# Hybrid attention block: rope order, depthwise convolution on one accumulator, evacuation engine choice and interleaving of the taps with attention C

A Trainium2 kernel in Tile, reviewed for correctness before it was run.

## The reference

~~~python
import math
import jax, jax.numpy as jnp
from jax import lax
import numpy as np
D_MODEL = 1024
BATCH = 1
SEQ = 512
DEPTH = 2
GRID_W = 64
CTX_LEN = 256
HEAD_DIM = 64
N_GROUPS = 4
GROUP_W = D_MODEL // N_GROUPS
A_HEADS = GROUP_W // HEAD_DIM
A_KV_HEADS = A_HEADS // 2
A_WINDOW = 128
BLK = 128
CONV_CH = GROUP_W
CONV_K = 31
C_HEADS = GROUP_W // HEAD_DIM
C_QK_DIM = HEAD_DIM // 2
C_V_DIM = HEAD_DIM
D_HEADS = GROUP_W // HEAD_DIM
NA_KH = 8
NA_KW = 16
FFN_HIDDEN = -(-8 * D_MODEL // (3 * 256)) * 256
PROJ_SIZES = (A_HEADS * HEAD_DIM, A_KV_HEADS * HEAD_DIM, A_KV_HEADS * HEAD_DIM,
              2 * CONV_CH,
              C_HEADS * 2 * C_QK_DIM, C_HEADS * 2 * C_QK_DIM, C_HEADS * C_V_DIM,
              D_HEADS * HEAD_DIM, D_HEADS * HEAD_DIM, D_HEADS * HEAD_DIM)
IN_WIDTH = sum(PROJ_SIZES)
SPLIT_IDX = tuple(int(v) for v in np.cumsum(PROJ_SIZES)[:-1])
MIX_WIDTH = A_HEADS * HEAD_DIM + CONV_CH + C_HEADS * C_V_DIM + D_HEADS * HEAD_DIM
ROPE_BASE = 10000.0
EPS = 1e-6
NEG_INF = -1e30
kernel_name = "hybrid_parallel_groups_dit_block"
def rmsnorm(x, g):
    xf = x.astype(jnp.float32)
    r = lax.rsqrt(jnp.mean(xf * xf, axis=-1, keepdims=True) + EPS)
    return (xf * r).astype(x.dtype) * g
def layernorm(x, g, b):
    xf = x.astype(jnp.float32)
    mu = jnp.mean(xf, axis=-1, keepdims=True)
    var = jnp.mean(jnp.square(xf - mu), axis=-1, keepdims=True)
    return ((xf - mu) * lax.rsqrt(var + EPS)).astype(x.dtype) * g + b
def modulate(h, shift, scale):
    return h * (1 + scale) + shift
def axial_rope(n_tok, dim):
    t = jnp.arange(n_tok)
    row = (t // GRID_W).astype(jnp.float32)
    col = (t % GRID_W).astype(jnp.float32)
    nf = dim // 4
    inv = ROPE_BASE ** (-jnp.arange(nf, dtype=jnp.float32) / nf)
    ang = jnp.concatenate([row[:, None] * inv, col[:, None] * inv], axis=-1)
    return jnp.cos(ang), jnp.sin(ang)
def apply_rope(x, cos, sin):
    half = x.shape[-1] // 2
    shape = (1, x.shape[1]) + (1,) * (x.ndim - 3) + (half,)
    cs = cos.reshape(shape).astype(x.dtype)
    sn = sin.reshape(shape).astype(x.dtype)
    x1, x2 = x[..., :half], x[..., half:]
    return jnp.concatenate([x1 * cs - x2 * sn, x1 * sn + x2 * cs], axis=-1)
def project(h, w_in):
    b, n = h.shape[:2]
    qa, ka, va, ub, qc, kc, vc, qd, kd, vd = jnp.split(h @ w_in, SPLIT_IDX, axis=-1)
    return (qa.reshape(b, n, A_HEADS, HEAD_DIM), ka.reshape(b, n, A_KV_HEADS, HEAD_DIM),
            va.reshape(b, n, A_KV_HEADS, HEAD_DIM), ub,
            qc.reshape(b, n, C_HEADS, 2, C_QK_DIM), kc.reshape(b, n, C_HEADS, 2, C_QK_DIM),
            vc.reshape(b, n, C_HEADS, C_V_DIM),
            qd.reshape(b, n, D_HEADS, HEAD_DIM), kd.reshape(b, n, D_HEADS, HEAD_DIM),
            vd.reshape(b, n, D_HEADS, HEAD_DIM))
def ctx_attn(q, k, v, sink=None):
    b, l, h, d = q.shape
    g = k.shape[2]
    r = h // g
    qg = q.reshape(b, l, g, r, d)
    s = jnp.einsum('blgrd,bmgd->bgrlm', qg, k).astype(jnp.float32) * (d ** -0.5)
    if sink is not None:
        s_sink = jnp.broadcast_to(sink.astype(jnp.float32).reshape(1, g, r, 1, 1), s.shape[:-1] + (1,))
        s = jnp.concatenate([s, s_sink], axis=-1)
    p = jax.nn.softmax(s, axis=-1)[..., :l].astype(v.dtype)
    return jnp.einsum('bgrlm,bmgd->blgrd', p, v).reshape(b, l, h * d)
def window_gqa(q, k, v, kc, vc, sink):
    b, s_len, h, d = q.shape
    g = k.shape[2]
    r = h // g
    nb = s_len // BLK
    qb = q.reshape(b, nb, BLK, g, r, d)
    def band(t):
        tp = jnp.pad(t, ((0, 0), (BLK, BLK), (0, 0), (0, 0))).reshape(b, nb + 2, BLK, g, d)
        return jnp.concatenate([tp[:, :-2], tp[:, 1:-1], tp[:, 2:]], axis=2)
    kb, vb = band(k), band(v)
    scale = d ** -0.5
    s_loc = jnp.einsum('bnqgrd,bnkgd->bgrnqk', qb, kb).astype(jnp.float32) * scale
    s_ctx = jnp.einsum('bnqgrd,blgd->bgrnql', qb, kc).astype(jnp.float32) * scale
    blocks = jnp.arange(nb)[:, None, None] * BLK
    qpos = blocks + jnp.arange(BLK)[None, :, None]
    kpos = blocks + jnp.arange(3 * BLK)[None, None, :] - BLK
    valid = (jnp.abs(qpos - kpos) <= A_WINDOW) & (kpos >= 0) & (kpos < s_len)
    s_loc = jnp.where(valid, s_loc, NEG_INF)
    s_sink = jnp.broadcast_to(sink.astype(jnp.float32).reshape(1, g, r, 1, 1, 1), s_ctx.shape[:-1] + (1,))
    p = jax.nn.softmax(jnp.concatenate([s_loc, s_ctx, s_sink], axis=-1), axis=-1).astype(v.dtype)
    nk = 3 * BLK
    l = kc.shape[1]
    out = (jnp.einsum('bgrnqk,bnkgd->bnqgrd', p[..., :nk], vb)
           + jnp.einsum('bgrnql,blgd->bnqgrd', p[..., nk:nk + l], vc))
    return out.reshape(b, s_len, h * d)
def conformer_conv(u, w_dw, b_dw, ln_g, ln_b):
    a, gate = jnp.split(u, 2, axis=-1)
    h = a * jax.nn.sigmoid(gate)
    h = lax.conv_general_dilated(h, w_dw, window_strides=(1,),
                                 padding=((CONV_K // 2, CONV_K // 2),),
                                 dimension_numbers=('NWC', 'WIO', 'NWC'),
                                 feature_group_count=CONV_CH) + b_dw
    return jax.nn.silu(layernorm(h, ln_g, ln_b))
def diff_weights(q, k, v, lam):
    s = jnp.einsum('bqhmd,bkhmd->bhmqk', q, k).astype(jnp.float32) * (C_QK_DIM ** -0.5)
    p = jax.nn.softmax(s, axis=-1)
    w = (p[:, :, 0] - lam * p[:, :, 1]).astype(v.dtype)
    return jnp.einsum('bhqk,bkhd->bqhd', w, v)
def diff_out(o, subln_g, lambda_init):
    b, n, h, dv = o.shape
    return (rmsnorm(o, subln_g) * (1.0 - lambda_init)).reshape(b, n, h * dv)
def diff_attention_latent(q, k, v, kc, vc, lam):
    b, s_len = q.shape[:2]
    nb = s_len // BLK
    keys = jnp.concatenate([k, kc], axis=1)
    vals = jnp.concatenate([v, vc], axis=1)
    qb = jnp.moveaxis(q.reshape(b, nb, BLK, C_HEADS, 2, C_QK_DIM), 1, 0)
    o = lax.map(lambda qi: diff_weights(qi, keys, vals, lam), qb)
    return jnp.moveaxis(o, 0, 1).reshape(b, s_len, C_HEADS, C_V_DIM)
def neighbourhood_attn(q, k, v, kc, vc, rpb):
    b, s_len, h, d = q.shape
    rows = s_len // GRID_W
    kh = min(NA_KH, rows)
    qg = q.reshape(b, rows, GRID_W, h, d)
    kg = k.reshape(b, rows, GRID_W, h, d)
    vg = v.reshape(b, rows, GRID_W, h, d)
    r = jnp.arange(rows)
    rs = jnp.clip(r - kh // 2, 0, rows - kh)
    rows_idx = rs[:, None] + jnp.arange(kh)[None, :]
    kw_ = kg[:, rows_idx]
    vw_ = vg[:, rows_idx]
    cq = jnp.arange(GRID_W)
    cs = jnp.clip(cq - NA_KW // 2, 0, GRID_W - NA_KW)
    col_valid = (cq[None, :] >= cs[:, None]) & (cq[None, :] < cs[:, None] + NA_KW)
    dr = rows_idx - r[:, None] + (NA_KH - 1)
    dc = jnp.clip(cq[None, :] - cq[:, None], -(NA_KW - 1), NA_KW - 1) + (NA_KW - 1)
    bias = rpb.astype(jnp.float32)[:, dr[:, None, :, None], dc[None, :, None, :]]
    scale = d ** -0.5
    s_loc = jnp.einsum('brqhd,brkwhd->bhrqkw', qg, kw_).astype(jnp.float32) * scale + bias[None]
    s_loc = jnp.where(col_valid[:, None, :], s_loc, NEG_INF).reshape(b, h, rows, GRID_W, kh * GRID_W)
    s_ctx = jnp.einsum('brqhd,blhd->bhrql', qg, kc).astype(jnp.float32) * scale
    p = jax.nn.softmax(jnp.concatenate([s_loc, s_ctx], axis=-1), axis=-1).astype(v.dtype)
    nk = kh * GRID_W
    p_loc = p[..., :nk].reshape(b, h, rows, GRID_W, kh, GRID_W)
    out = (jnp.einsum('bhrqkw,brkwhd->brqhd', p_loc, vw_)
           + jnp.einsum('bhrql,blhd->brqhd', p[..., nk:], vc))
    return out.reshape(b, s_len, h * d)
def hybrid_mixer(hx, hc, w_in, w_out, sink, conv_w, conv_b, conv_ln_g, conv_ln_b,
                 lam, subln_g, lambda_init, rpb, rope_a, rope_c, ctx_out):
    qa, ka, va, ub, qc, kc, vc, qd, kd, vd = project(hx, w_in)
    qa_c, ka_c, va_c, ub_c, qc_c, kc_c, vc_c, qd_c, kd_c, vd_c = project(hc, w_in)
    qa, ka = apply_rope(qa, *rope_a), apply_rope(ka, *rope_a)
    qc, kc = apply_rope(qc, *rope_c), apply_rope(kc, *rope_c)
    y_a = window_gqa(qa, ka, va, ka_c, va_c, sink)
    y_b = conformer_conv(ub, conv_w, conv_b, conv_ln_g, conv_ln_b)
    y_c = diff_out(diff_attention_latent(qc, kc, vc, kc_c, vc_c, lam), subln_g, lambda_init)
    y_d = neighbourhood_attn(qd, kd, vd, kd_c, vd_c, rpb)
    yx = jnp.concatenate([y_a, y_b, y_c, y_d], axis=-1) @ w_out
    if not ctx_out:
        return yx, None
    yc_a = ctx_attn(qa_c, ka_c, va_c, sink)
    yc_b = conformer_conv(ub_c, conv_w, conv_b, conv_ln_g, conv_ln_b)
    yc_c = diff_out(diff_weights(qc_c, kc_c, vc_c, lam), subln_g, lambda_init)
    yc_d = ctx_attn(qd_c, kd_c, vd_c)
    yc = jnp.concatenate([yc_a, yc_b, yc_c, yc_d], axis=-1) @ w_out
    return yx, yc
def swiglu(h, w_gate, w_up, w_down):
    return (jax.nn.silu(h @ w_gate) * (h @ w_up)) @ w_down
def setup_inputs(seed: int = 0) -> dict:
    key = jax.random.key(seed)
    ks = jax.random.split(key, 25)
    nrm = lambda k, shape, s: jax.random.normal(k, shape, jnp.float32) * s
    D, F = D_MODEL, FFN_HIDDEN
    return {
        'x': nrm(ks[0], (BATCH, SEQ, D), 1.0),
        'c': nrm(ks[1], (BATCH, D), 1.0),
        'ctx': nrm(ks[2], (BATCH, CTX_LEN, D), 1.0),
        'c_ctx': nrm(ks[3], (D,), 1.0),
        'norm1_g': 1.0 + nrm(ks[4], (DEPTH, D), 0.1),
        'norm2_g': 1.0 + nrm(ks[5], (DEPTH, D), 0.1),
        'w_ada': nrm(ks[6], (DEPTH, D, 6 * D), 0.5 * D ** -0.5),
        'b_ada': nrm(ks[7], (DEPTH, 6 * D), 0.02),
        'w_in': nrm(ks[8], (DEPTH, D, IN_WIDTH), D ** -0.5),
        'w_out': nrm(ks[9], (DEPTH, MIX_WIDTH, D), MIX_WIDTH ** -0.5),
        'attn_sink': nrm(ks[10], (DEPTH, A_HEADS), 1.0),
        'conv_w': nrm(ks[11], (DEPTH, CONV_K, 1, CONV_CH), CONV_K ** -0.5),
        'conv_b': nrm(ks[12], (DEPTH, CONV_CH), 0.02),
        'conv_ln_g': 1.0 + nrm(ks[13], (DEPTH, CONV_CH), 0.1),
        'conv_ln_b': nrm(ks[14], (DEPTH, CONV_CH), 0.02),
        'diff_lq1': nrm(ks[15], (DEPTH, C_QK_DIM), 0.1),
        'diff_lk1': nrm(ks[16], (DEPTH, C_QK_DIM), 0.1),
        'diff_lq2': nrm(ks[17], (DEPTH, C_QK_DIM), 0.1),
        'diff_lk2': nrm(ks[18], (DEPTH, C_QK_DIM), 0.1),
        'diff_subln_g': 1.0 + nrm(ks[19], (DEPTH, C_V_DIM), 0.1),
        'na_rpb': nrm(ks[20], (DEPTH, D_HEADS, 2 * NA_KH - 1, 2 * NA_KW - 1), 0.1),
        'w_gate': nrm(ks[21], (DEPTH, D, F), D ** -0.5),
        'w_up': nrm(ks[22], (DEPTH, D, F), D ** -0.5),
        'w_down': nrm(ks[23], (DEPTH, F, D), F ** -0.5),
        'final_g': 1.0 + nrm(ks[24], (D,), 0.1),
    }
def reference(x, c, ctx, c_ctx, norm1_g, norm2_g, w_ada, b_ada, w_in, w_out, attn_sink,
              conv_w, conv_b, conv_ln_g, conv_ln_b, diff_lq1, diff_lk1, diff_lq2, diff_lk2,
              diff_subln_g, na_rpb, w_gate, w_up, w_down, final_g):
    s_len = x.shape[1]
    rope_a = axial_rope(s_len, HEAD_DIM)
    rope_c = axial_rope(s_len, C_QK_DIM)
    sc = jax.nn.silu(c)
    scc = jax.nn.silu(c_ctx)
    for l in range(DEPTH):
        ctx_needed = l < DEPTH - 1
        mx = sc @ w_ada[l] + b_ada[l]
        mc = scc @ w_ada[l] + b_ada[l]
        sh1, sc1, g1, sh2, sc2, g2 = jnp.split(mx[:, None, :], 6, axis=-1)
        csh1, csc1, cg1, csh2, csc2, cg2 = jnp.split(mc, 6, axis=-1)
        lambda_init = 0.8 - 0.6 * math.exp(-0.3 * l)
        lam = (jnp.exp(jnp.sum(diff_lq1[l].astype(jnp.float32) * diff_lk1[l].astype(jnp.float32)))
               - jnp.exp(jnp.sum(diff_lq2[l].astype(jnp.float32) * diff_lk2[l].astype(jnp.float32)))
               + lambda_init)
        hx = modulate(rmsnorm(x, norm1_g[l]), sh1, sc1)
        hc = modulate(rmsnorm(ctx, norm1_g[l]), csh1, csc1)
        yx, yc = hybrid_mixer(hx, hc, w_in[l], w_out[l], attn_sink[l], conv_w[l], conv_b[l],
                              conv_ln_g[l], conv_ln_b[l], lam, diff_subln_g[l], lambda_init,
                              na_rpb[l], rope_a, rope_c, ctx_needed)
        x = x + g1 * yx
        x = x + g2 * swiglu(modulate(rmsnorm(x, norm2_g[l]), sh2, sc2), w_gate[l], w_up[l], w_down[l])
        if ctx_needed:
            ctx = ctx + cg1 * yc
            ctx = ctx + cg2 * swiglu(modulate(rmsnorm(ctx, norm2_g[l]), csh2, csc2),
                                     w_gate[l], w_up[l], w_down[l])
    return rmsnorm(x, final_g)
_drawn_inputs = setup_inputs
def setup_inputs(seed=0):
    import zlib
    import numpy as np
    out = dict(_drawn_inputs(seed))
    spreads = {}
    factors = {'norm1_g': 2.672,
     'attn_sink': 64.0,
     'conv_b': 8.0,
     'conv_ln_g': 3.744,
     'conv_ln_b': 8.0,
     'diff_lq1': 8.0,
     'diff_lk1': 8.0,
     'diff_lq2': 8.0,
     'diff_lk2': 7.139,
     'diff_subln_g': 3.607,
     'na_rpb': 8.0}
    for name, (base, spread) in spreads.items():
        noise = np.random.default_rng([zlib.crc32(name.encode()), seed]).standard_normal(out[name].shape)
        drawn = base * np.exp(spread * noise) if base else spread * noise
        out[name] = __import__('jax').numpy.asarray(drawn.astype(out[name].dtype))
    for name, factor in factors.items():
        out[name] = (out[name] * factor).astype(out[name].dtype)
    return out
~~~

## The kernel before

This version passed the check below.

Parts that the change does not touch are left out, as marked.

~~~python
import math
import numpy as np
import concourse.bass as bass
import concourse.tile as tile
from concourse import mybir
F32 = mybir.dt.float32
F32R = mybir.dt.float32r
AF = mybir.ActivationFunctionType
ALU = mybir.AluOpType
AX = mybir.AxisListType
PSUM = bass.MemoryType.PSUM
DRAM = bass.MemoryType.DRAM
P = 128
D = 1024
NK = D // P
SEQ = 512
CTX = 256
NT = SEQ + CTX
DEPTH = 2
F = 2816
NF = F // P
GW = 64
EPS = 1e-6
BIG = 1e30
HUGE = 3e38
CTX0 = 528
HW_ = 784
CQ, CK, CV = 1024, 1280, 1536
DQ, DK, DV = 1792, 2048, 2304
UB = 512
QSC_AD = -0.125
QSC_C = -(32.0 ** -0.5)
CONV_K = 31
CONV_P = 20
PADC = 15
HPW = PADC + SEQ + PADC + CTX + PADC
ACW = SEQ + PADC + CTX
RPW = 96
C_CA, C_SA, C_CC, C_SC, C_END = 0, 512, 1024, 1536, 2048
def f32(ap):
    return ap.bitcast(F32)
class Hybrid:
    def __init__(self, tc, t, out):
        self.tc = tc
        self.nc = tc.nc
        self.t = t
        self.out = out
        self.n = 0
        self.need = None
    def pool(self, name, side="left", space=None):
# ... lines 51 to 58 left out
        return self.tc.alloc_tile_pool(**kw)
    def tl(self, pool, shape, tag, bufs=1, dt=F32):
        self.n += 1
        return pool.tile(list(shape), dt, tag=tag, name=f"{tag}_{self.n}", bufs=bufs)
    PSUM_TAGS = {
# ... lines 64 to 105 left out
    def split_tiles(self, pool=None, tag="w", bufs=3):
# ... lines 107 to 109 left out
        return hi, lo
    def split(self, hi, lo, src, scale=None, pool=False):
        nc = self.nc
        if scale is None:
# ... lines 114 to 119 left out
    def ahead(self, w, c0):
        self.pre[w.tensor.name, w.offset, c0] = self.w_unit(w, c0)
    def w_unit(self, w, c0, pool=False):
        got = self.pre.pop((w.tensor.name, w.offset, c0), None)
        if got:
# ... lines 125 to 130 left out
    def w_mixed(self, w, c0):
        raws = [self.load_raw(self.w_cols(w, c0)), self.load_raw(self.w_cols(w, c0 + P))]
        k8 = lambda a: a.rearrange("p (k f) -> p k f", f=P)
        for part in range(2):
# ... lines 135 to 138 left out
            yield k8(hi), k8(lo)
    def mm3(self, out, st, mv, first, last):
        mm = self.nc.tensor.matmul
        mm(out, st[0], mv[0], start=first, stop=False)
# ... lines 143 to 188 left out
    def setup_late(self):
# ... lines 190 to 239 left out
        for c in range(16):
            self.dma(self.rpt[:, c, :], self.rpd[:, 39 - c:71 - c])
    def ada_load(self, l, vec, h, kk):
        tag, bufs, dt, pool = self.atags[self.an % len(self.atags)]
        self.an += 1
# ... lines 245 to 253 left out
    def ada_half(self, l, vec, h, raws, b4=None):
# ... lines 255 to 278 left out
        for v in range(2):
# ... lines 280 to 282 left out
            else:
                g = self.gcol[:, i * 16 + l * 8 + 4 * h:i * 16 + l * 8 + 4 * h + 4]
                nc.vector.scalar_tensor_tensor(dst, src, 1.0, g, op0=ALU.add, op1=ALU.mult)
    def ada_gen(self, lst, alternate=False):
        items = [(l, vec, h) for l, vec in lst for h in range(2)]
        if alternate:
# ... lines 289 to 338 left out
    def norm_pair(self, l, i, xns, pr, H, pool, tag=None, tmps=None):
# ... lines 340 to 343 left out
        if pr[0] == 0 and not i:
            for a in H[0] + H[1]:
                self.nc.vector.tensor_copy(a[:, :, 512:520], f32(a[:, :, 0:8]))
    def unit(self, w, H, nctx, order=None, split_lat=False):
        lat = self.ps("pu")
        ctx = self.ps("pu")[:, 0:256] if nctx else None
        def hk(k, i, c0, c1):
# ... lines 351 to 355 left out
            return a[:, c0:c1]
        split_lat = split_lat or self.half
        groups = [(lat, 0, 512)] if not split_lat else [(lat[:, 0:256], 0, 256), (lat[:, 256:512], 256, 512)]
        if nctx:
            groups.insert(0 if split_lat else 1, (ctx, CTX0, CTX0 + 256))
        for o, c0, c1 in groups:
            for k in range(NK):
                st = (w[0][:, k, :], w[1][:, k, :])
                if c0 == CTX0:
                    mv = [H[i][k // 4][:, k % 4, c0:c1] for i in range(2)]
                else:
                    mv = [hk(k, i, c0, c1) for i in range(2)]
                self.mm3(o, st, mv, k == 0, k == NK - 1)
        return lat, ctx
    def abreast(self, ws, outs, H, groups, by_k):
        todo = [(k, n, g) for k in range(NK) for n in range(len(ws)) for g in range(len(groups))]
# ... lines 372 to 386 left out
                outs.append((self.ps("pu"), self.ps("pu")[:, 0:256] if nctx else None))
        groups = [(0, 0, 256), (0, 256, 512)] if not by_k else [(0, 0, 512)]
        if nctx:
            groups.insert(0, (1, CTX0, CTX0 + 256))
        for g in [groups] if by_k else [[g] for g in groups]:
            self.abreast(ws, [[o[1] if x else o[0][:, a:b] for x, a, b in g] for o in outs], H, g, by_k)
            if between:
                between()
                between = None
        self.first = dict(zip(c0s, outs))
    def unit_b(self, l, c0, H, nctx):
        got = self.first.pop(c0, None)
        return got or self.unit(self.w_unit(self.t["w_in"][l], c0, True), H, nctx)
    def rope(self, lat, ct, st, pm, pool):
        nc = self.nc
        e = self.tl(pool, [P, 512], "rt", 4)
        nc.scalar.copy(e, lat[:, 0:512])
        sw = self.ps("pt")
        nc.tensor.matmul(sw[:, 0:512], self.perm[:, pm * P:(pm + 1) * P], e, start=True, stop=True)
        v = self.tl(pool, [P, 512], "rt", 4)
        nc.vector.tensor_tensor(v, sw[:, 0:512], self.cs[:, st:st + 512], op=ALU.mult)
        nc.vector.tensor_tensor(e, e, self.cs[:, ct:ct + 512], op=ALU.mult)
        nc.gpsimd.tensor_tensor(e, e, v, op=ALU.add)
        return e
    QKB = 12
    def qk_unit(self, u, H, ctx, scale, pool, rope=None, order=None):
        hi, lo = (self.tl(pool, [P, NT], "qk", self.QKB, F32R) for _ in range(2))
        lat, cx = self.unit(u, H, ctx, order)
        if ctx:
            self.split(hi[:, SEQ:NT], lo[:, SEQ:NT], cx, scale)
        r = self.rope(lat, *rope, pool) if rope else lat
        self.split(hi[:, 0:SEQ], lo[:, 0:SEQ], r, scale)
        return hi, lo
    def v_turned(self, u, pool, dst):
        lat, ctx = u
        a, b = (self.tl(pool, [P, 512], "rt", 4) for _ in range(2))
        self.nc.scalar.copy(a, lat)
        self.nc.scalar.copy(b[:, 0:CTX], ctx)
        self.tr_copy([a[:, n * P:(n + 1) * P] for n in range(4)], dst[:, 0:4])
        self.tr_copy([b[:, n * P:(n + 1) * P] for n in range(2)], dst[:, 4:6])
    def split2(self, hi, lo, u, scale=None):
        lat, ctx = u
        self.split(hi[:, 0:SEQ], lo[:, 0:SEQ], lat, scale)
        if ctx is not None:
            self.split(hi[:, SEQ:NT], lo[:, SEQ:NT], ctx, scale)
    def tr_copy(self, blocks, dst, tag="pt"):
        cap = self.ptags[tag][0] // P
        for a in range(0, len(blocks), cap):
            b = min(len(blocks), a + cap)
            pt = self.ps(tag)
            for i in range(a, b):
                self.nc.tensor.transpose(pt[:, (i - a) * P:(i - a + 1) * P], blocks[i], self.ident)
            if len(dst.shape) == 3:
                self.evac(dst[:, a:b], pt[:, 0:(b - a) * P].rearrange("p (t c) -> p t c", c=P))
            else:
                self.evac(dst[:, a * P:b * P], pt[:, 0:(b - a) * P])
    def evac(self, dst, src):
        n = int(np.prod(src.shape[1:]))
        if self.load[0] <= self.load[1] * 2.0:
            self.load[0] += n
            self.nc.scalar.copy(dst, src)
        else:
            self.load[1] += n
            self.nc.vector.tensor_copy(dst, src)
    def v_units(self, w, c0, H, out, pool=False):
        ws = []
        for i in range(2):
            raw = self.load_raw(w.rearrange("(k p) f -> p k f", p=P)[:, 4 * i:4 * i + 4, c0:c0 + 256])
            hi, lo = self.split_tiles()
            self.split(hi, lo, raw, None, pool)
            ws.append([a.rearrange("p (k f) -> p k f", f=256) for a in (hi, lo)])
        def tokens(x, k, n):
            a = H[x][k // 4][:, k % 4]
            if n >= 4:
# ... lines 461 to 470 left out
    def v_to(self, V):
        return lambda i, ps: self.nc.scalar.copy(V[:, 2 * i:2 * i + 2, :], ps.rearrange("p (t c) -> p t c", t=2))
    def proj_c(self, l, H, pool, u):
        w = self.t["w_in"][l]
        if u == 0:
            self.qkc = {}
        for nm, c0, sc, cx in (("q", CQ, QSC_C, l == 0), ("k", CK, None, True)):
            self.qkc[nm, u] = self.qk_unit(self.w_unit(w, c0 + u * P), H, cx, sc, pool, (C_CC, C_SC, 1))
            yield
        if u == 0:
            yield from self.v_units(w, CV, H, self.v_to(self.VC))
    def ahead_b(self, l):
        for c0 in self.B0:
            self.ahead(self.t["w_in"][l], c0)
    B0 = (UB + 256, UB, UB + 256 + P)
    def proj_b(self, l, H, pool, u):
        nc, t = self.nc, self.t
        w = t["w_in"][l]
# ... lines 489 to 496 left out
        parts = [(0, SEQ, PADC, 0)] + ([(SEQ, NT, 2 * PADC + SEQ, 1)] if cx else [])
        for a0, a1, _, i in parts:
            nc.scalar.activation(tg[:, a0:a1], g[i], AF.Tanh, scale=0.5)
        wd = NT if cx else SEQ
        nc.vector.tensor_scalar(tg[:, 0:wd], tg[:, 0:wd], 0.5, 0.5, op0=ALU.mult, op1=ALU.add)
        yield
        a = self.unit_b(l, UB + u * P, H, cx)
        for a0, a1, c0, i in parts:
            nc.vector.tensor_tensor(hp[:, c0:c0 + a1 - a0], tg[:, a0:a1], a[i], op=ALU.mult)
        yield
    def proj_d(self, l, H, pool, u):
        w = self.t["w_in"][l]
        if u == 0:
            self.qkd = {}
        for nm, c0, sc in (("q", DQ, QSC_AD), ("k", DK, None)):
            self.qkd[nm, u] = self.qk_unit(self.w_unit(w, c0 + u * P, True), H, l == 0 or nm == "k", sc, pool, None, nm)
            yield
    def proj_a(self, l, H, pool):
        w = self.t["w_in"][l]
        rope = (C_CA, C_SA, 0)
        self.qka = {"k": self.qk_unit(self.w_unit(w, 256), H, True, None, pool, rope)}
        yield
        self.v_turned(self.unit(self.w_unit(w, 384, True), H, True), pool, self.VA)
        yield
        for x, wu in enumerate(self.w_mixed(w, 0)):
            self.qka["q", x] = self.qk_unit(wu, H, l == 0, QSC_AD, pool, rope)
            yield
    def pv(self, parts, dest):
        nc = self.nc
        po = self.ps(self.pv_tag)
        n = len(parts[0])
        self.burst_of([lambda i=i, j=j: nc.tensor.matmul(po[64 * j:64 * j + 64, 0:P], *parts[j][i], start=(i == n - 1),
                                                         stop=(i == 0)) for i in reversed(range(n)) for j in range(2)])
        src = po[:, 0:P]
        if len(dest.shape) == 3:
            src = src.rearrange("p (r c) -> p r c", r=dest.shape[1])
        nc.scalar.copy(dest, src)
    def mm_rows(self, outs, qs, ks, rows):
        return [lambda o=o, q=q[a][r], k=k[b][r], i=i: self.nc.tensor.matmul(o, q, k, start=(i == 0), stop=(i == 2))
                for i, (a, b) in enumerate(((0, 0), (0, 1), (1, 0))) for o, q, k, r in zip(outs, qs, ks, rows)]
    def blk(self, PT, i):
        return PT[:, i * P:(i + 1) * P]
    def c_attn(self, l, u):
        nc = self.nc
        q_ = self.lay[l]
        if u == 0:
            self.nblk = 0
            self.L0 = self.tl(self.cpool, [P, 6, 4], "L0", 1)
        L0 = self.L0
        Q, K = self.qkc["q", u], self.qkc["k", u]
        for n in range(6 if l == 0 else 4):
            lat = n < 4
            w = NT if lat else CTX
            nb = w // P
            PT = []
            for j in range(2):
                h = 2 * u + j
                rows = [slice(64 * j + 32 * m, 64 * j + 32 * m + 32) for m in range(2)]
                pss = self.ps2("sc")
                qs = [[a[:, n * P:(n + 1) * P] for a in Q]] * 2
                self.burst_of([f for c0, c1, o in (((0, 512, 0), (512, NT, 512)) if lat else ((512, NT, 0),)) for f in
                               self.mm_rows([ps[:, o:o + c1 - c0] for ps in pss], qs, [[a[:, c0:c1] for a in K]] * 2, rows)])
                Pm = []
                lm = self.small(1, "l1")
                for m in range(2):
                    nm = self.small(1, "nm")
                    Pm.append(self.a_s())
                    nc.vector.tensor_tensor_reduce(out=Pm[m][:, 0:w], in0=pss[m][:, 0:w],
                                                   in1=self.zcol.to_broadcast([P, w]),
                                                   scale=1.0, scalar=HUGE, op0=ALU.add, op1=ALU.min, accum_out=nm)
                    nc.scalar.activation(Pm[m][:, 0:w], Pm[m][:, 0:w], AF.Exp, scale=-1.0, bias=nm,
                                         accum_out=L0[:, n, h:h + 1] if m == 0 else lm)
                rl = self.small(1, "rl")
                nc.vector.reciprocal(rl, lm)
                cf = self.small(1, "cf")
                nc.vector.scalar_tensor_tensor(cf, L0[:, n, h:h + 1], q_["nlam"], rl, op0=ALU.mult, op1=ALU.mult)
                self.nblk += 1
                if l or self.nblk % 2 == 0:
                    nc.scalar.activation(Pm[1][:, 0:w], Pm[1][:, 0:w], AF.Copy, scale=cf)
                    nc.gpsimd.tensor_tensor(Pm[0][:, 0:w], Pm[0][:, 0:w], Pm[1][:, 0:w], op=ALU.add)
                else:
                    nc.vector.scalar_tensor_tensor(Pm[0][:, 0:w], Pm[1][:, 0:w], cf, Pm[0][:, 0:w],
                                                   op0=ALU.mult, op1=ALU.add)
                PT.append(self.a_pt())
                self.tr_copy([Pm[0][:, b * P:(b + 1) * P] for b in range(nb)], PT[j])
                yield
            self.pv([[(self.VC[:, kb, (2 * u + j) * 64:(2 * u + j) * 64 + 64], self.blk(PT[j], kb - 6 + nb))
                      for kb in range(6 - nb, 6)] for j in range(2)], self.yg["C"][:, u, n * P:(n + 1) * P])
    def c_norm(self, l, pool):
        nc = self.nc
        q_ = self.lay[l]
        L0 = self.L0
        yc = self.yg["C"]
        for pr in range(3 if l == 0 else 2):
            pt = self.ps('pu')
            for e in range(2):
                for kt in range(2):
                    n = pr * 2 + e
                    c = e * 256 + kt * P
                    nc.tensor.transpose(pt[:, c:c + P], yc[:, kt, n * P:(n + 1) * P], self.ident)
            sq = self.tl(pool, [P, 512], "rt", 4)
            nc.scalar.activation(sq, pt[:, 0:512], AF.Square)
            ss = self.small(8, "ss8", 2)
            nc.vector.tensor_reduce(ss, sq.rearrange("p (a c) -> p a c", c=64), axis=AX.X, op=ALU.add)
            le = self.small(8, "le8", 2)
            lv = L0[:, 2 * pr:2 * pr + 2, :].rearrange("p a b -> p (a b)")
            nc.vector.scalar_tensor_tensor(le, lv, EPS, lv, op0=ALU.mult, op1=ALU.mult)
            nc.vector.scalar_tensor_tensor(ss, ss, 1.0 / 64, le, op0=ALU.mult, op1=ALU.add)
            rs = self.small(8, "rs8", 2)
            self.pow_m05(rs, ss, 8)
# ... lines 607 to 611 left out
            for e in range(2):
                for kt in range(2):
                    nc.tensor.transpose(pb[:, kt * 256 + e * P:kt * 256 + e * P + P],
                                        yn[:, e * 256 + kt * P:e * 256 + kt * P + P], self.ident)
            nc.scalar.activation(self.yg["C"][:, :, pr * 256:(pr + 1) * 256],
                                 pb[:, 0:512].rearrange("p (k q) -> p k q", k=2), AF.Copy, scale=q_["sub"])
            yield 2.0
    def a_pt(self):
        return self.tl(self.c1, [P, NT], "PT", 4)
    def a_s(self):
        return self.tl(self.c1, [P, NT], "Pm", 4)
    HALVES = (slice(0, 64), slice(64, 128))
    def ctx_attn(self, Q, K, vts, sinks, dest, tag):
# ... lines 625 to 630 left out
        PT = []
        for ps, sinkn in zip(pss, sinks):
            S = self.a_s()
# ... lines 634 to 656 left out
    def d_bias(self, l, h, pool):
        nc = self.nc
        B = self.tl(pool, [P, 8, 32], "dB", 2)
# ... lines 660 to 673 left out
    def d_attn(self, l, pool, u):
        nc = self.nc
        vh = lambda tb, j: self.VD[:, tb, (2 * u + j) * 64:(2 * u + j) * 64 + 64]
        Q, K = self.qkd["q", u], self.qkd["k", u]
# ... lines 678 to 681 left out
        for g in range(4):
# ... lines 683 to 693 left out
            PT = []
            for j in range(2):
                n0 = nbs[j][:, ty].rearrange("p b k c -> p (b k c)")
                bias = bass.AP(n0.tensor, n0.offset, ap=[list(n0.ap[0]), [(3 - ty) * 256, 2], [1, 256]])
                S = self.a_s()
# ... lines 699 to 717 left out
    def a_attn(self, l, x):
# ... lines 719 to 722 left out
        Q, K = self.qka["q", x], self.qka["k"]
        sinks = [q_["sinkn"][:, 2 * g + x:2 * g + x + 1] for g in range(2)]
        yv = self.yg["A"][:, x]
        for n in range(4):
            lo, hi = max(0, n - 1), min(3, n + 1)
            wl = (hi - lo + 1) * P
            w = wl + CTX
            qs = [[a[:, n * P:(n + 1) * P] for a in Q]] * 2
            pss = self.ps2("sc")
            self.burst_of(
                self.mm_rows([ps[:, 512 - wl:512] for ps in pss], qs, [[a[:, lo * P:(hi + 1) * P] for a in K]] * 2, self.HALVES)
                + self.mm_rows([ps[:, 512:768] for ps in pss], qs, [[a[:, SEQ:NT] for a in K]] * 2, self.HALVES))
            PT = []
            for g in range(2):
                S = self.a_s()
# ... lines 738 to 740 left out
                if n == 3:
                    v2 = lambda a: a.rearrange("p (a k) -> p a k", a=2)
                    sv, pv = v2(sv), v2(pv)
                    mv = bass.AP(mk.tensor, mk.offset, ap=[list(mk.ap[0]), [384, 2], [1, 256]])
                else:
                    mv = mk[:, 640 - w:640]
                nc.vector.tensor_tensor_reduce(out=sv, in0=pv, in1=mv, scale=1.0, scalar=sinks[g],
                                               op0=ALU.add, op1=ALU.min, accum_out=nm)
                ls = self.small(1, "ls")
                nc.scalar.activation(S[:, 0:w + 1], S[:, 0:w + 1], AF.Exp, scale=-1.0, bias=nm, accum_out=ls)
                PT.append(self.a_pt())
                self.soft_dst(S, w, ls, PT[g], "pt")
                yield
            self.pv([[(vh(tb, g), self.blk(PT[g], s)) for s, tb in enumerate(list(range(lo, hi + 1)) + [4, 5])]
                     for g in range(2)], yv[:, n * P:(n + 1) * P])
        if l == 0:
            yield from self.ctx_attn(Q, K, [lambda tb, g=g: vh(tb, g) for g in range(2)], sinks, yv[:, SEQ:NT], "sc")
    def conv_taps(self, l, pool, u):
        nc = self.nc
        w = ACW if l == 0 else SEQ
        acc = self.tl(self.cv, [P, ACW], "accd", 1)
        hp = self.hp[u]
        accp = self.tl(self.cv, [P, ACW], "accp", 1)
        nv = CONV_K - CONV_P
        for k in range(CONV_P):
            wc = self.wcol[:, l * 62 + 2 * k + u:l * 62 + 2 * k + u + 1]
            src = hp[:, k:k + w]
            if k == 0:
                nc.scalar.activation(accp[:, 0:w], src, AF.Identity, scale=wc, bias=self.vcol[:, 2 * l + u:2 * l + u + 1])
            else:
                pr = self.tl(self.cv, [P, ACW], "cpr", 2)
                nc.scalar.activation(pr[:, 0:w], src, AF.Copy, scale=wc)
                nc.gpsimd.tensor_tensor(accp[:, 0:w], accp[:, 0:w], pr[:, 0:w], op=ALU.add)
            for j in range(k * nv // CONV_P, (k + 1) * nv // CONV_P):
                kk = CONV_P + j
                wc = self.wcol[:, l * 62 + 2 * kk + u:l * 62 + 2 * kk + u + 1]
                src = hp[:, kk:kk + w]
                if j == 0:
                    nc.vector.tensor_scalar(acc[:, 0:w], src, wc, None, op0=ALU.mult)
                else:
                    nc.vector.scalar_tensor_tensor(acc[:, 0:w], src, wc, acc[:, 0:w], op0=ALU.mult, op1=ALU.add)
            yield
        for a0, a1, c0 in ((0, SEQ, 0), (SEQ, NT, ACW - CTX))[:1 if l else 2]:
            nc.gpsimd.tensor_tensor(self.yg["B"][:, u, a0:a1], accp[:, c0:c0 + a1 - a0], acc[:, c0:c0 + a1 - a0],
                                    op=ALU.add)
    def conv_norm(self, l, pool):
        nc = self.nc
        q = self.lay[l]
        nt = 6 if l == 0 else 4
        xns = []
        for n in range(nt):
            pt = self.ps('pu')
            for u in range(2):
                nc.tensor.transpose(pt[:, u * P:(u + 1) * P], self.yg["B"][:, u, n * P:(n + 1) * P], self.ident)
            st = self.small(6, "bst", 4)
            nc.vector.bn_stats(st, pt[:, 0:256])
            mv = self.small(2, "bmv", 4)
            nc.vector.bn_aggr(mv, st)
            rs = self.small(1, "brs", 4)
            nc.vector.tensor_scalar(rs, mv[:, 1:2], EPS, None, op0=ALU.add)
            self.pow_m05(rs, rs, 1)
            if n % 3 == 0:
                x3 = self.tl(pool, [P, NT], "qk", self.QKB)
            xn = x3[:, n % 3 * 256:n % 3 * 256 + 256]
            nc.vector.tensor_scalar(xn, pt[:, 0:256], mv[:, 0:1], rs, op0=ALU.subtract, op1=ALU.mult)
            xns.append(xn)
            yield 1.0
        for u in range(2):
            for n0, n1 in ((0, 4), (4, 6))[:1 if l else 2]:
                pt = self.ps('pu')
                wd = (n1 - n0) * P
                for n in range(n0, n1):
                    nc.tensor.transpose(pt[:, (n - n0) * P:(n - n0 + 1) * P], xns[n][:, u * P:(u + 1) * P], self.ident)
                y = self.yg["B"][:, u, n0 * P:n1 * P]
                nc.scalar.activation(y, pt[:, 0:wd], AF.Identity, scale=q["hln"](u),
                                     bias=q["hln"](2 + u))
                th = self.tl(pool, [P, 512], "rt", 4)
                nc.scalar.activation(th[:, 0:wd], y, AF.Tanh)
                nc.vector.scalar_tensor_tensor(y, th[:, 0:wd], 1.0, y, op0=ALU.add, op1=ALU.mult)
                yield 1.0
    def beside(self, main, side, nm, ns):
        k = i = 0
        for _ in main:
# ... lines 824 to 829 left out
    def take(self, gen, n):
        for _ in range(n):
            yield next(gen)
    def chain(self, *gens):
        for g in gens:
            yield from g
    def mix2(self, a, b, n, rest=True):
        for c in a:
            for _ in range(n):
# ... lines 839 to 843 left out
    def load_wo(self, l, wo, pool, ks):
        for k in ks:
# ... lines 846 to 857 left out
            yield 1.0
    def gate_bcast(self, l, i, nv, pool):
        res = []
        for v in range(nv):
# ... lines 862 to 877 left out
    def layer(self, l):
# ... lines 879 to 884 left out
        if l == 0:
# ... lines 886 to 902 left out
            H = self.alloc_h(hTp)
# ... lines 904 to 910 left out
        if l == 0:
            xts = [self.tl(yp, [P, 2, NT], "y" + n) for n in "ABCD"]
            for pr in order:
                xns = self.norm_rows([xs[i] for i in pr], npool)
                for kh in range(2):
                    pt = self.ps().rearrange("p (k t) -> p k t", k=4)
                    for kk in range(4):
                        for j in range(2):
                            kt = kh * 4 + kk
                            nc.tensor.transpose(pt[:, kk, j * P:(j + 1) * P], xns[j][:, kt * P:(kt + 1) * P], self.ident)
                    for a in range(2):
                        dst = xts[2 * kh + a][:, :, pr[0] * P:pr[0] * P + 256]
                        (nc.scalar.copy if a else nc.vector.tensor_copy)(dst, pt[:, 2 * a:2 * a + 2, :])
            self.psum_pop()
            for kt in range(NK):
                x, hi, lo = xts[kt // 2][:, kt % 2, :], H[0][kt // 4][:, kt % 4, :], H[1][kt // 4][:, kt % 4, :]
                tmp = self.tl(npool, [P, HW_], "ntmp", 3)
                for v, c0, c1, o in ((1, SEQ, NT, CTX0), (0, 0, SEQ, 0)):
                    sh, gs = self.mcol(0, 0, v, kt)
                    nc.scalar.activation(hi[:, o:o + c1 - c0], x[:, c0:c1], AF.Identity, scale=gs, bias=sh)
                    nc.vector.tensor_scalar(tmp[:, o:o + c1 - c0], x[:, c0:c1], gs, sh, op0=ALU.mult, op1=ALU.add)
                nc.vector.tensor_copy(hi[:, SEQ:CTX0], f32(hi[:, 0:16]))
                nc.vector.tensor_copy(tmp[:, SEQ:CTX0], tmp[:, 0:16])
                (nc.gpsimd if kt % 4 in (1, 3) else nc.vector).tensor_tensor(lo, tmp, f32(hi), op=ALU.subtract)
        if l:
            self.psum_pop()
# ... lines 937 to 941 left out
        npool.release()
        if l == 0:
            self.setup_late()
        if l == 1:
            for i in range(4):
                self.dma(self.xpark[i], xs[i])
        xp.release()
        if l == 1:
            yp = self.pool("yT", "left")
        self.pv_tag = "pt"
        self.yg = {n: self.tl(yp, [P, 2, NT], "y" + n) for n in "ABCD"}
        c1 = self.c1 = self.pool("mixc", "left")
        self.cv = self.pool("conv", "left")
        self.VC = self.tl(c1, [P, 6, 256], "V", 1)
        self.VA = self.tl(c1, [P, 6, P], "VA", 1)
        self.load = [0, 0]
        def taps():
            for u in range(2):
                yield from self.conv_taps(l, c1, u)
        tp = taps()
        for u in range(2):
            for _ in self.mix2(self.proj_b(l, H, c1, u), tp if u else iter(()), 1, False):
                pass
        self.burst, self.ada_tag, self.atags = 0, "pt", [("wraw", 3, F32, self.wst)]
        adas = self.ada_gen([(0, 3)] if l == 0 else [])
        for _ in self.mix2(self.mix2(self.proj_c(l, H, c1, 0), tp, 3, False), adas, 2, False):
            pass
        for _ in adas:
            pass
        held = {}
        wo, wa = [], (6, 2)[l]
        nq = 6 if cx else 4
        def d_rest():
            yield from self.mix2(self.proj_d(l, H, c1, 1), tp, 5, False)
            for _ in tp:
                pass
            self.cv.release()
            c2 = held["c2"] = self.pool("mixd", "left")
            self.VD = self.tl(c2, [P, 6, 256], "VD", 1)
            self.maskd = self.tl(c2, [P, 768], "mask")
            self.dma(self.maskd, t["maskd"])
            for u in range(2):
                self.v_turned(self.unit(self.w_unit(t["w_in"][l], DV + u * P, True), H, True, "k"), c1,
                              self.VD[:, :, u * P:(u + 1) * P])
                yield
        def rest():
            yield from pa
            self.half = 0
            hTp.release()
            held["wop"] = self.pool("wo", "right")
            self.maska = self.tl(held["c2"], [P, 768], "mask")
            self.dma(self.maska[:, 0:640], t["maska"])
            yield from self.c_norm(l, c1)
            yield from self.conv_norm(l, c1)
        def more():
            self.burst, self.ada_tag = 15, ("pu", "pt")[l]
            self.atags = [("wraw", 3, F32, self.wst), ("whi", 3, F32R, self.wst), ("wlo", 3, F32R, self.wst)]
            both = [self.load_wo(l, wo, held["wop"], range(wa)), self.ada_gen([(l, 2)])]
            yield from self.chain(*both[::-1 if l else 1])
        self.half = 1
        self.beside(self.c_attn(l, 0), self.mix2(self.chain(self.proj_c(l, H, c1, 1), self.proj_d(l, H, c1, 0)), tp, 4, False),
                    2 * nq, 4)
        self.beside(self.c_attn(l, 1), d_rest(), 2 * nq, 4)
        self.psum_pop()
        self.psum_push("e")
        dn = 10 if cx else 8
        pa = self.proj_a(l, H, c1)
        self.beside(self.d_attn(l, held["c2"], 0), self.take(pa, 3), dn, 3)
        self.beside(self.d_attn(l, held["c2"], 1), rest(), dn, 14 if cx else 9)
        self.psum_pop()
        self.psum_push("c")
        self.pv_tag = "pu"
        self.beside(self.chain(self.a_attn(l, 0), self.a_attn(l, 1)), more(), 2 * dn, 12)
        wop = held["wop"]
        held["c2"].release()
        c1.release()
        self.psum_pop()
        self.psum_pop()
# ... lines 1020 to 1036 left out
        self.ada_tag, self.burst, self.atags = "ada", 0, [("wraw", 3, F32, self.wst), ("araw", 1, F32, op)]
        adas = self.ada_gen([(0, 4)] if l == 0 else [])
        for f, nm in ((0, "w_gate"), (0, "w_up"), (1, "w_gate")):
            self.ahead(t[nm][l], f * P)
# ... lines 1041 to 1097 left out
        W = NT if cx else SEQ
# ... lines 1099 to 1102 left out
        for part in (4, 2, 4, 4, 4, 4):
# ... lines 1104 to 1144 left out
            for pr in order[1:] + order[:1] if cx and last else order if cx else order[1:]:
                for i in pr:
# ... lines 1147 to 1170 left out
                    for n, c in enumerate(halves):
                        nc.vector.tensor_tensor(tmp[:, c], ps[:, c], g2[0][:, c], op=ALU.mult)
                        nc.vector.tensor_tensor(xs[i][:, c], xs[i][:, c], tmp[:, c], op=ALU.add)
                        nc.scalar.activation(junk[:, c], xs[i][:, c], AF.Square, accum_out=ss[:, n:n + 1])
                        eng = nc.vector if i == 3 else nc.gpsimd
                        eng.tensor_tensor(tmp[:, c], xs[i][:, c], fin[:, c], op=ALU.mult)
                    rs = self.small(1, "rs")
                    nc.vector.tensor_tensor(rs, ss[:, 0:1], ss[:, 1:2], op=ALU.add)
                    nc.vector.tensor_scalar(rs, rs, 1.0 / D, EPS, op0=ALU.mult, op1=ALU.add)
                    self.pow_m05(rs, rs, 1)
                    for n, c in enumerate(halves):
                        if n:
                            nc.scalar.activation(tmp[:, c], tmp[:, c], AF.Copy, scale=rs)
                        else:
                            nc.vector.tensor_scalar(tmp[:, c], tmp[:, c], rs, None, op0=ALU.mult)
# ... lines 1186 to 1194 left out
                p.release()
            self.psum_pop()
            self.drp.release()
def _constants():
    c = np.zeros((P, C_END), np.float32)
    perm = np.zeros((P, 2, P), np.float32)
    tt = np.arange(SEQ)
    row = (tt // GW).astype(np.float32)
    col = (tt % GW).astype(np.float32)
    for dim, cc, ss in ((64, C_CA, C_SA), (32, C_CC, C_SC)):
        nf = dim // 4
        inv = (np.float32(10000.0) ** (-np.arange(nf, dtype=np.float32) / np.float32(nf))).astype(np.float32)
        ang = np.concatenate([row[:, None] * inv, col[:, None] * inv], axis=1)
        p = np.arange(P)
        idx = p % (dim // 2)
        sgn = np.where(p % dim < dim // 2, -1.0, 1.0).astype(np.float32)
        c[:, cc:cc + SEQ] = np.cos(ang).astype(np.float32).T[idx]
        c[:, ss:ss + SEQ] = np.sin(ang).astype(np.float32).T[idx] * sgn[:, None]
        perm[p, 0 if dim == 64 else 1, p ^ (dim // 2)] = 1.0
    i = np.arange(P)
    ma = np.zeros((P, 5, P), np.float32)
    ma[:, 0] = np.where(i[None, :] >= i[:, None], 0.0, BIG)
    ma[:, 2] = np.where(i[None, :] <= i[:, None], 0.0, BIG)
    md = np.full((P, 3, 2, 8, 16), BIG, np.float32)
    cc = np.arange(16)
    tcols = {j: 16 * j - 8 + cc for j in (1, 2, 3)}
    tcols[0] = np.where(cc < 8, 56 + cc, cc - 8)
    for ty, (g, wins) in enumerate(((0, (0, 1)), (1, (1, 2)), (3, (3, 0)))):
        for p in range(P):
            cq = 16 * g + p % 16
            cs = min(max(cq - 8, 0), GW - 16)
            for b, j in enumerate(wins):
                ok = (tcols[j] >= cs) & (tcols[j] < cs + 16)
                md[p, ty, b] = np.where(ok, 0.0, BIG)[None, :]
    return {"cst": c, "eye": np.eye(P, dtype=np.float32), "perm": perm.reshape(P, 256), "maska": ma.reshape(P, 640), "maskd": md.reshape(P, 768)}
_INS = ["x", "c", "ctx", "c_ctx", "norm1_g", "norm2_g", "w_ada", "b_ada", "w_in", "w_out", "attn_sink", "conv_w",
        "conv_b", "conv_ln_g", "conv_ln_b", "diff_lq1", "diff_lk1", "diff_lq2", "diff_lk2", "diff_subln_g", "na_rpb",
        "w_gate", "w_up", "w_down", "final_g"]
def kernel(**inputs):
    import concourse.bacc as _bacc
    from concourse.bass_utils import run_bass_kernel_spmd as _run
    nc = _bacc.Bacc("TRN2", target_bir_lowering=False, num_devices=1, dynamic_dma_scratch_size=1024)
    arrays, t = {}, {}
    for name in _INS:
        arrays[name] = np.ascontiguousarray(inputs[name])
    arrays.update(_constants())
    for name, a in arrays.items():
        t[name] = nc.dram_tensor("in_" + name, a.shape, mybir.dt.from_np(a.dtype), kind="ExternalInput").ap()
    out = nc.dram_tensor("out_0", (1, SEQ, D), F32, kind="ExternalOutput").ap()
    with tile.TileContext(nc, schedule_with_timeline_sim=True) as tc:
        Hybrid(tc, t, out).run()
    r = _run(nc, [{"in_" + n: a for n, a in arrays.items()}], core_ids=[0])
    return r.results[0]["out_0"]
~~~

## The change

The change moves elementwise work off GpSimd and ScalarE and onto VectorE. Rope multiplies by the sine before the permutation matmul, so the projection is read straight from PSUM. All 31 convolution taps run in one fused multiply-add chain whose last tap writes the group output directly. Attention C combines its two softmaxes with one fused instruction, while PSUM evacuations stay on ScalarE until the convolution ends. The taps are now interleaved with the attention generator, and projections run as full 512-column groups.

~~~diff
--- before.py
+++ after.py
@@ -30,9 +30,8 @@
 UB = 512
 QSC_AD = -0.125
 QSC_C = -(32.0 ** -0.5)
 CONV_K = 31
-CONV_P = 20
 PADC = 15
 HPW = PADC + SEQ + PADC + CTX + PADC
 ACW = SEQ + PADC + CTX
 RPW = 96
@@ -398,16 +397,14 @@
         got = self.first.pop(c0, None)
         return got or self.unit(self.w_unit(self.t["w_in"][l], c0, True), H, nctx)
     def rope(self, lat, ct, st, pm, pool):
         nc = self.nc
-        e = self.tl(pool, [P, 512], "rt", 4)
-        nc.scalar.copy(e, lat[:, 0:512])
+        e, v = (self.tl(pool, [P, 512], "rt", 4) for _ in range(2))
+        nc.vector.tensor_tensor(v, lat[:, 0:512], self.cs[:, st:st + 512], op=ALU.mult)
+        nc.vector.tensor_tensor(e, lat[:, 0:512], self.cs[:, ct:ct + 512], op=ALU.mult)
         sw = self.ps("pt")
-        nc.tensor.matmul(sw[:, 0:512], self.perm[:, pm * P:(pm + 1) * P], e, start=True, stop=True)
-        v = self.tl(pool, [P, 512], "rt", 4)
-        nc.vector.tensor_tensor(v, sw[:, 0:512], self.cs[:, st:st + 512], op=ALU.mult)
-        nc.vector.tensor_tensor(e, e, self.cs[:, ct:ct + 512], op=ALU.mult)
-        nc.gpsimd.tensor_tensor(e, e, v, op=ALU.add)
+        nc.tensor.matmul(sw[:, 0:512], self.perm[:, pm * P:(pm + 1) * P], v, start=True, stop=True)
+        nc.vector.tensor_tensor(e, sw[:, 0:512], e, op=ALU.add)
         return e
     QKB = 12
     def qk_unit(self, u, H, ctx, scale, pool, rope=None, order=None):
         hi, lo = (self.tl(pool, [P, NT], "qk", self.QKB, F32R) for _ in range(2))
@@ -441,9 +438,9 @@
             else:
                 self.evac(dst[:, a * P:b * P], pt[:, 0:(b - a) * P])
     def evac(self, dst, src):
         n = int(np.prod(src.shape[1:]))
-        if self.load[0] <= self.load[1] * 2.0:
+        if self.act_evac or self.load[0] <= self.load[1] * 2.0:
             self.load[0] += n
             self.nc.scalar.copy(dst, src)
         else:
             self.load[1] += n
@@ -539,9 +536,8 @@
     def c_attn(self, l, u):
         nc = self.nc
         q_ = self.lay[l]
         if u == 0:
-            self.nblk = 0
             self.L0 = self.tl(self.cpool, [P, 6, 4], "L0", 1)
         L0 = self.L0
         Q, K = self.qkc["q", u], self.qkc["k", u]
         for n in range(6 if l == 0 else 4):
@@ -569,15 +565,10 @@
                 rl = self.small(1, "rl")
                 nc.vector.reciprocal(rl, lm)
                 cf = self.small(1, "cf")
                 nc.vector.scalar_tensor_tensor(cf, L0[:, n, h:h + 1], q_["nlam"], rl, op0=ALU.mult, op1=ALU.mult)
-                self.nblk += 1
-                if l or self.nblk % 2 == 0:
-                    nc.scalar.activation(Pm[1][:, 0:w], Pm[1][:, 0:w], AF.Copy, scale=cf)
-                    nc.gpsimd.tensor_tensor(Pm[0][:, 0:w], Pm[0][:, 0:w], Pm[1][:, 0:w], op=ALU.add)
-                else:
-                    nc.vector.scalar_tensor_tensor(Pm[0][:, 0:w], Pm[1][:, 0:w], cf, Pm[0][:, 0:w],
-                                                   op0=ALU.mult, op1=ALU.add)
+                nc.vector.scalar_tensor_tensor(Pm[0][:, 0:w], Pm[1][:, 0:w], cf, Pm[0][:, 0:w],
+                                               op0=ALU.mult, op1=ALU.add)
                 PT.append(self.a_pt())
                 self.tr_copy([Pm[0][:, b * P:(b + 1) * P] for b in range(nb)], PT[j])
                 yield
             self.pv([[(self.VC[:, kb, (2 * u + j) * 64:(2 * u + j) * 64 + 64], self.blk(PT[j], kb - 6 + nb))
@@ -759,31 +750,21 @@
         nc = self.nc
         w = ACW if l == 0 else SEQ
         acc = self.tl(self.cv, [P, ACW], "accd", 1)
         hp = self.hp[u]
-        accp = self.tl(self.cv, [P, ACW], "accp", 1)
-        nv = CONV_K - CONV_P
-        for k in range(CONV_P):
+        for k in range(CONV_K):
             wc = self.wcol[:, l * 62 + 2 * k + u:l * 62 + 2 * k + u + 1]
-            src = hp[:, k:k + w]
             if k == 0:
-                nc.scalar.activation(accp[:, 0:w], src, AF.Identity, scale=wc, bias=self.vcol[:, 2 * l + u:2 * l + u + 1])
+                nc.scalar.activation(acc[:, 0:w], hp[:, 0:w], AF.Identity, scale=wc,
+                                     bias=self.vcol[:, 2 * l + u:2 * l + u + 1])
+            elif k < CONV_K - 1:
+                nc.vector.scalar_tensor_tensor(acc[:, 0:w], hp[:, k:k + w], wc, acc[:, 0:w], op0=ALU.mult, op1=ALU.add)
             else:
-                pr = self.tl(self.cv, [P, ACW], "cpr", 2)
-                nc.scalar.activation(pr[:, 0:w], src, AF.Copy, scale=wc)
-                nc.gpsimd.tensor_tensor(accp[:, 0:w], accp[:, 0:w], pr[:, 0:w], op=ALU.add)
-            for j in range(k * nv // CONV_P, (k + 1) * nv // CONV_P):
-                kk = CONV_P + j
-                wc = self.wcol[:, l * 62 + 2 * kk + u:l * 62 + 2 * kk + u + 1]
-                src = hp[:, kk:kk + w]
-                if j == 0:
-                    nc.vector.tensor_scalar(acc[:, 0:w], src, wc, None, op0=ALU.mult)
-                else:
-                    nc.vector.scalar_tensor_tensor(acc[:, 0:w], src, wc, acc[:, 0:w], op0=ALU.mult, op1=ALU.add)
+                for a0, a1, c0 in ((0, SEQ, 0), (SEQ, NT, ACW - CTX))[:1 if l else 2]:
+                    c1 = c0 + a1 - a0
+                    nc.vector.scalar_tensor_tensor(self.yg["B"][:, u, a0:a1], hp[:, k + c0:k + c1], wc, acc[:, c0:c1],
+                                                   op0=ALU.mult, op1=ALU.add)
             yield
-        for a0, a1, c0 in ((0, SEQ, 0), (SEQ, NT, ACW - CTX))[:1 if l else 2]:
-            nc.gpsimd.tensor_tensor(self.yg["B"][:, u, a0:a1], accp[:, c0:c0 + a1 - a0], acc[:, c0:c0 + a1 - a0],
-                                    op=ALU.add)
     def conv_norm(self, l, pool):
         nc = self.nc
         q = self.lay[l]
         nt = 6 if l == 0 else 4
@@ -953,30 +934,31 @@
         c1 = self.c1 = self.pool("mixc", "left")
         self.cv = self.pool("conv", "left")
         self.VC = self.tl(c1, [P, 6, 256], "V", 1)
         self.VA = self.tl(c1, [P, 6, P], "VA", 1)
-        self.load = [0, 0]
+        self.load, self.act_evac = [0, 0], True
         def taps():
             for u in range(2):
                 yield from self.conv_taps(l, c1, u)
         tp = taps()
         for u in range(2):
-            for _ in self.mix2(self.proj_b(l, H, c1, u), tp if u else iter(()), 1, False):
+            for _ in self.mix2(self.proj_b(l, H, c1, u), tp if u else iter(()), 3, False):
                 pass
         self.burst, self.ada_tag, self.atags = 0, "pt", [("wraw", 3, F32, self.wst)]
         adas = self.ada_gen([(0, 3)] if l == 0 else [])
-        for _ in self.mix2(self.mix2(self.proj_c(l, H, c1, 0), tp, 3, False), adas, 2, False):
+        for _ in self.mix2(self.mix2(self.proj_c(l, H, c1, 0), tp, 6, False), adas, 2, False):
             pass
         for _ in adas:
             pass
         held = {}
         wo, wa = [], (6, 2)[l]
         nq = 6 if cx else 4
         def d_rest():
-            yield from self.mix2(self.proj_d(l, H, c1, 1), tp, 5, False)
+            yield from self.proj_d(l, H, c1, 1)
             for _ in tp:
                 pass
             self.cv.release()
+            self.act_evac = False
             c2 = held["c2"] = self.pool("mixd", "left")
             self.VD = self.tl(c2, [P, 6, 256], "VD", 1)
             self.maskd = self.tl(c2, [P, 768], "mask")
             self.dma(self.maskd, t["maskd"])
@@ -997,12 +979,12 @@
             self.burst, self.ada_tag = 15, ("pu", "pt")[l]
             self.atags = [("wraw", 3, F32, self.wst), ("whi", 3, F32R, self.wst), ("wlo", 3, F32R, self.wst)]
             both = [self.load_wo(l, wo, held["wop"], range(wa)), self.ada_gen([(l, 2)])]
             yield from self.chain(*both[::-1 if l else 1])
-        self.half = 1
-        self.beside(self.c_attn(l, 0), self.mix2(self.chain(self.proj_c(l, H, c1, 1), self.proj_d(l, H, c1, 0)), tp, 4, False),
-                    2 * nq, 4)
-        self.beside(self.c_attn(l, 1), d_rest(), 2 * nq, 4)
+        self.half = 0
+        self.beside(self.mix2(self.c_attn(l, 0), tp, 1 + l, False),
+                    self.chain(self.proj_c(l, H, c1, 1), self.proj_d(l, H, c1, 0)), 2 * nq, 4)
+        self.beside(self.mix2(self.c_attn(l, 1), tp, 1 + l, False), d_rest(), 2 * nq, 4)
         self.psum_pop()
         self.psum_push("e")
         dn = 10 if cx else 8
         pa = self.proj_a(l, H, c1)
@@ -1206,9 +1188,9 @@
         inv = (np.float32(10000.0) ** (-np.arange(nf, dtype=np.float32) / np.float32(nf))).astype(np.float32)
         ang = np.concatenate([row[:, None] * inv, col[:, None] * inv], axis=1)
         p = np.arange(P)
         idx = p % (dim // 2)
-        sgn = np.where(p % dim < dim // 2, -1.0, 1.0).astype(np.float32)
+        sgn = np.where(p % dim < dim // 2, 1.0, -1.0).astype(np.float32)
         c[:, cc:cc + SEQ] = np.cos(ang).astype(np.float32).T[idx]
         c[:, ss:ss + SEQ] = np.sin(ang).astype(np.float32).T[idx] * sgn[:, None]
         perm[p, 0 if dim == 64 else 1, p ^ (dim // 2)] = 1.0
     i = np.arange(P)
~~~

## The check

The check is the build for the chip, then a run in the instruction-level simulator with its race detector on. The run must end, and the outputs must be finite and agree with the reference within bounds. The ways it can end:

A. it passes
B. a data race: two accesses to the same memory (SBUF, PSUM or DRAM) that nothing orders, a PSUM bank conflict among them
C. a semaphore race: a wait that different increments can meet, or an increment or clear that is not ordered with a wait and can change what the wait sees
D. deadlock or hang: instructions wait on each other for ever, whether the build finds the cycle, the simulator stops, or the run times out
E. NaN or inf turns up in an output or on the way
F. wrong values: finite, but they differ from the reference by more than the check allows
G. a read of memory that was never written or still holds another tile's data, or an access out of bounds
H. the build refuses the kernel: no space, an operand or instruction that the hardware rules do not allow, or a check of the builder such as low-precision accumulation
I. the chip stops the program with an error

## The review, before the run

**Rope.** The old result was `x[p]*cos[p] + sgn[p]*sin[p]*x[p^h]`. The new code forms `v = lat * sin * sgn'` and permutes `v`, so row p receives `x[p^h]*sgn'[p^h]*sin[p^h]`. Since `idx = p % (dim//2)` is equal for p and p^h, the sine is the right one. The sign needs `sgn'[p^h] = sgn[p]`, and the flipped `np.where(..., 1.0, -1.0)` gives that. `perm` is its own transpose.

Each VectorE instruction in rope has one PSUM input (`lat` or `sw`) and one SBUF input. The skill page on PSUM allows one PSUM tensor input. The add into `e` is in place at equal indices. Two `rt` slots of four are live, and none is held across a yield.

**Convolution indices.** `HPW` is 15+512+15+256+15 = 813 and `ACW` is 783. Tap 30 reads to column 813 at most. The context segment starts at `ACW - CTX` = 527, and context data sits in `hp` at 542 = 527+15, so the centre tap lines up. The last tap reads `hp[:, k + c0:k + c1]` with `acc[:, c0:c1]`, the same alignment. Taps 0, 1..29 and 30 are each used once, and the bias enters once at tap 0. The local `c1` in `conv_taps` hides nothing that method uses.

**Convolution initialisation.** `acc[:, 0:w]` is fully written by the activation before it is read. The `hp` columns read are the same as before.

**Convolution buffers.** `accd` has one slot. The second unit's first write comes after the first unit's last tap in code order, so the slot frees. ScalarE writes tap 0 and VectorE does the rest; Tile tracks both on the tile. `yg["B"]` is finished inside the generator at tap 30, before `conv_norm` in `rest()`.

**Tap counts.** There are now 62 steps. `proj_b(1)` takes about 6, all of unit 0, so `self.hp[1]` is not read early. `proj_c(0)` runs after both `proj_b` generators are exhausted. The first `c_attn` adds 12 in layer 0 and 16 in layer 1. Any remainder is drained by `for _ in tp` in `d_rest` before `self.cv.release()`. Later `next` calls from the main mix meet an exhausted generator. `mix2` already had to accept that, because it is called with `iter(())`. `tp` is driven from main and side in turn, never nested. The mix yields as often as `c_attn` (2*nq), so the `beside` ratio holds.

**Slots.** `qk` has 12: C takes 8 and D unit 0 takes 4. D unit 1 reuses C unit 0 after its attention. That order is unchanged. The conv pool only shrinks.

**`half = 0`.** `lat` becomes one 512-column group, exactly one fp32 bank, and the context is a second `pu` tile. `k == 0` starts each group, so accumulation is sound. The D projections with `order` now call `hk` with 0..512 instead of two halves. The body is not shown, but a slice by column group works for both. The access pattern keeps its rank and only a count changes.

**Attention C.** The fused `scalar_tensor_tensor` on `Pm[0]` is the branch that half the layer-0 blocks already used. `nblk` has no visible use left.

**Evacuation.** `act_evac` is set beside `self.load`, and `evac` already needed `self.load`. It is cleared in `d_rest` and set again in layer 1. An earlier hidden call would need a hidden `self.load`, and would then fail for lack of `act_evac`. No visible line suggests one.

**Numerics.** A sequential fp32 sum of 31 terms differs from the old split by rounding only. The rope products round as before.

The least trusted place is `hk` with `order` at full width, then the first use of `act_evac`.

A 0.88, B 0.01, C 0.01, D 0.02, E 0.01, F 0.03, G 0.01, H 0.03, I 0.00

Forecast: A

## The result

The version passed the check. It also gave the right result on a Trainium2 chip.

## Which parts matter

Each of these was run through the same check:

- the change without its part at lines 34 to 409 (from `CONV_P = 20`) of the kernel before: gave wrong values ("output 0 (1, 512, 1024): relative error 7.123e-01 (under 2e-2 is asked for); farthest at (0, 173, 200): 2.8364267349243164 for -4.435352325439453")
- the change without its part at lines 445 to 543 (from `if self.load[0] <= self.load[1] * 2.0:`) of the kernel before: passed the check

## Why

**Rope sign and order.** This is the tightest coupling in the change. The new code multiplies by the sine first (`nc.vector.tensor_tensor(v, lat[:, 0:512], self.cs[:, st:st + 512], op=ALU.mult)`) and permutes `v` afterwards. Row p therefore receives the sine and sign of row `p ^ (dim // 2)`.

The sine agrees because `idx = p % (dim // 2)` is the same for both rows. The sign does not, so the table had to flip to `np.where(p % dim < dim // 2, 1.0, -1.0)`. For dim 64, row 0 receives `v[32] = -x[32]*sin`, and row 32 receives `v[0] = +x[0]*sin`. These are the sine terms of the reference's `x1 * cs - x2 * sn` and `x1 * sn + x2 * cs`. The same loop fills the dim 32 table.

One run decides this. Leaving out the part at lines 34 to 409 restores the old rope while the flipped table stays, and the output is wrong with relative error 7.123e-01. The other line in that part, `CONV_P = 20`, has no visible use after the change. Old rope with the new sign turns every latent query and key of groups A and C by the negative angle. The opposite slip, new rope with the old sign, should do the same; it was not run.

**Rope operands.** Each VectorE instruction takes one tensor from PSUM (`lat` or `sw`) and one from SBUF. The Trainium skill's page "PSUM — Partial Sum Buffer" allows at most one PSUM tensor input. Adding `sw` to a product that had been left in PSUM would have broken that.

**Convolution chain.** ScalarE writes `acc[:, 0:w]` whole at tap 0, with the bias. VectorE adds taps 1 to 29 in place, and tap 30 writes `self.yg["B"]`. Tile sees each write and read of the tile and orders them, across engines and within VectorE.

In layer 0 `w` is 783. The context outputs sit at `acc` columns 527 to 783, and tap 30 reads `hp` columns 557 to 813, exactly to `HPW = 813`. A `c0` that left out the 15 pad columns would shift the context result.

**Taps against projections.** The 62 steps come from one generator. Unit 1's first step is the 32nd. The mix with `proj_b(1)` shows two yields at three steps each, so `hp[1]` is projected first, as far as the printed lines show. `for _ in tp` empties the generator before `self.cv.release()`. Without that drain, later taps could use a released pool; this was not run.

**Full-width groups.** With `self.half = 0`, `unit` builds `(lat, 0, 512)`: 512 fp32 columns, one bank. The D projections with `order` now pass 0..512 to `hk`, whose body is not printed apart from its `return a[:, c0:c1]`. The pass of the whole version shows that this works.

**Evacuation.** With the part at lines 445 to 543 left out, the old load rule returns and the check still passes. The flag chooses between two correct engines. The `nblk` reset in the same part is idle, since nothing printed reads it any more.

**Not settled.** No run isolates the convolution, the fused combine in `c_attn`, the mixing rates or `half`. Whether the change is faster is not shown.

## On a chip

The result states that this version also gave the right answer on a Trainium2 chip, so correctness there does not rest on the simulator alone. Nothing shown gives a time on the chip, so the gain from moving work to VectorE stays open.

## The review in hindsight

The forecast was right. The step that decided it was the rope identity: "The sign needs `sgn'[p^h] = sgn[p]`", together with the observation that `idx` is equal for both rows. The run with the old rope and the new table confirmed that the new table needs the new rope; the other half, new rope with the old table, was not run.

The review was also right that `act_evac`, set beside `self.load`, is there when `evac` needs it: the whole version built and ran. The run in which `evac` does not read the flag passed too.

Two steps were weaker. For `hk` with `order`, "a slice by column group works for both" was inferred without most of the body; the review named it as its least trusted place, and those lines are left out above. The review also did not weigh that `lat` is now held in PSUM for two VectorE multiplies instead of one ScalarE copy. That can lengthen the life of a `pu` tile, and the tag counts that bound it are left out too. The passing build and run closed both.

## What to carry to other kernels

When a multiply by a per-row table moves across a permutation, recompute the table at the permuted row: symmetric factors survive, signs may not. Check a constant table and the code that uses it as one edit, because here the new table without the new code gave an error of 0.71. When an elementwise operation starts to read a matmul result directly, count its PSUM tensor inputs, since a VectorE instruction may take at most one. An edit that only chooses which engine does a copy can be separated from the rest and run alone; still check that the engine can access both memories and that its waits cover the copy.
